# A change to a kernel

A Trainium2 kernel in Tile for eight cores. Each change is traced through the code before it is run; then its result is given, and at the end why.

## The inputs

From the reference program:

~~~python
D_MODEL = 2048
BATCH = 1
SEQ = 512
DEPTH = 1
DIFF_HEADS = 8
DIFF_D = 64
NSA_HEADS = 8
NSA_KV = 2
NSA_GROUP = NSA_HEADS // NSA_KV
NSA_DK = 128
NSA_DV = 128
CMP_LEN = 32
CMP_STRIDE = 16
CMP_HIDDEN = 256
SLC_LEN = 64
SLC_TOPK = 16
WINDOW = 512
N_BUCKETS = 32
MAX_DISTANCE = 128
D_FF = 5632
CONV_W = 3
Q_BLOCK = 128
EPS = 1e-6
NEG = -1e30
FORCE = 1e30
TINY = 1e-30
DIFF_QK = DIFF_HEADS * 2 * DIFF_D
DIFF_V = DIFF_HEADS * 2 * DIFF_D
NSA_Q = NSA_HEADS * NSA_DK
NSA_K = NSA_KV * NSA_DK
NSA_V = NSA_KV * NSA_DV
N_GATES = NSA_HEADS * 3
SPLIT_SIZES = (DIFF_QK, DIFF_QK, DIFF_V, NSA_Q, NSA_K, NSA_V, NSA_K, NSA_V, NSA_K, NSA_V, N_GATES)
IN_COLS = 2 * DIFF_QK + DIFF_V + NSA_Q + 3 * (NSA_K + NSA_V) + N_GATES
MIX_WIDTH = DIFF_HEADS * 2 * DIFF_D + NSA_HEADS * NSA_DV
kernel_name = 'hybrid_diffattn_nsa_convglu_block'
_drawn_inputs = setup_float32
def setup_float32(seed: int = 0) -> dict:
    key = jax.random.key(0)
    ks = jax.random.split(key, 24)
    f32 = jnp.float32
    def nrm(k, shape, scale):
        return jax.random.normal(k, shape, f32) * scale
    def gain(k, shape):
        return 1.0 + 0.05 * jax.random.normal(k, shape, f32)
    return {
        'x': nrm(ks[0], (BATCH, SEQ, D_MODEL), 1.0),
        'pre_mix_norm': gain(ks[1], (DEPTH, D_MODEL)),
        'w_in': nrm(ks[2], (DEPTH, D_MODEL, IN_COLS), D_MODEL ** -0.5),
        'lambda_q1': nrm(ks[3], (DEPTH, DIFF_D), 0.1),
        'lambda_k1': nrm(ks[4], (DEPTH, DIFF_D), 0.1),
        'lambda_q2': nrm(ks[5], (DEPTH, DIFF_D), 0.1),
        'lambda_k2': nrm(ks[6], (DEPTH, DIFF_D), 0.1),
        'diff_subln': gain(ks[7], (DEPTH, 2 * DIFF_D)),
        'cmp_pos_k': nrm(ks[8], (DEPTH, CMP_LEN, NSA_DK), 0.1),
        'cmp_pos_v': nrm(ks[9], (DEPTH, CMP_LEN, NSA_DV), 0.1),
        'cmp_k_w1': nrm(ks[10], (DEPTH, CMP_LEN * NSA_DK, CMP_HIDDEN), (CMP_LEN * NSA_DK) ** -0.5),
        'cmp_k_w2': nrm(ks[11], (DEPTH, CMP_HIDDEN, NSA_DK), CMP_HIDDEN ** -0.5),
        'cmp_v_w1': nrm(ks[12], (DEPTH, CMP_LEN * NSA_DV, CMP_HIDDEN), (CMP_LEN * NSA_DV) ** -0.5),
        'cmp_v_w2': nrm(ks[13], (DEPTH, CMP_HIDDEN, NSA_DV), CMP_HIDDEN ** -0.5),
        'rel_bias': nrm(ks[14], (N_BUCKETS, DIFF_HEADS + NSA_HEADS), 0.5),
        'w_out': nrm(ks[15], (DEPTH, MIX_WIDTH, D_MODEL), MIX_WIDTH ** -0.5),
        'post_mix_norm': gain(ks[16], (DEPTH, D_MODEL)),
        'pre_ffn_norm': gain(ks[17], (DEPTH, D_MODEL)),
        'w_up': nrm(ks[18], (DEPTH, D_MODEL, 2 * D_FF), D_MODEL ** -0.5),
        'conv_w': nrm(ks[19], (DEPTH, CONV_W, 2 * D_FF), CONV_W ** -0.5),
        'conv_b': nrm(ks[20], (DEPTH, 2 * D_FF), 0.01),
        'w_down': nrm(ks[21], (DEPTH, D_FF, D_MODEL), D_FF ** -0.5),
        'post_ffn_norm': gain(ks[22], (DEPTH, D_MODEL)),
    }
def setup_float32(seed=0):
    import zlib
    import numpy as np
    out = dict(_drawn_inputs(seed))
    spreads = {}
    factors = {'lambda_q2': 8.0, 'cmp_pos_k': 8.0, 'conv_b': 6.92}
    for name, (base, spread) in spreads.items():
        noise = np.random.default_rng([zlib.crc32(name.encode()), seed]).standard_normal(out[name].shape)
        drawn = base * np.exp(spread * noise) if base else spread * noise
        out[name] = __import__('jax').numpy.asarray(drawn.astype(out[name].dtype))
    for name, factor in factors.items():
        out[name] = (out[name] * factor).astype(out[name].dtype)
    return out
def setup_inputs():
    return {k: jnp.asarray(v).astype(jnp.bfloat16) for k, v in setup_float32(0).items()}
~~~

## The kernel

This version passes the check below.

~~~python
import math
import numpy as np
import ml_dtypes
import concourse.bass as bass
from concourse import mybir
BF = mybir.dt.bfloat16
F32 = mybir.dt.float32
AF = mybir.ActivationFunctionType
OP = mybir.AluOpType
AX = mybir.AxisListType
GROUPS = [list(range(8))]
ALL = ("core_a", "core_b", "hbm")
D = 2048
EPS = 1e-6
TINY = 1e-30
GC = math.sqrt(2.0 / math.pi)
NEG = -1e30
LAM_INIT = 0.8 - 0.6 * math.exp(-0.0)
def input_shard_spec():
    return {
        "w_down": (None, None, ALL),
        "w_out": (None, None, ALL),
        "post_mix_norm": (None, ALL),
        "pre_ffn_norm": (None, ALL),
        "post_ffn_norm": (None, ALL),
        "cmp_k_w1": (None, "hbm", None),
        "cmp_v_w1": (None, "hbm", None),
    }
def _bucket_table():
    n = np.arange(512)
    nf = np.maximum(n, 1).astype(np.float32)
    large = 16 + (np.log(nf / np.float32(16)) / np.float32(math.log(8.0)) * np.float32(16)).astype(np.int32)
    large = np.minimum(large, 31)
    b = np.where(n < 16, n, large)
    e = np.zeros((33, 640), np.float32)
    for t in range(640):
        delta = 511 - t
        if delta < 0:
            e[32, t] = 1.0
        else:
            e[b[delta], t] = 1.0
    return e
def kernel(tc, ins, outs):
    nc = tc.nc
    bf16 = ml_dtypes.bfloat16
    out = outs[0]
    ident_d = nc.inline_tensor(np.eye(128, dtype=np.float32).astype(bf16), name="ident_c")
    identf_d = nc.inline_tensor(np.eye(128, dtype=np.float32), name="identf_c")
    flip_d = nc.inline_tensor(np.eye(128, dtype=np.float32)[::-1].copy().astype(bf16), name="flip_c")
    onehot_d = nc.inline_tensor(_bucket_table().astype(bf16), name="onehot_c")
    q = np.arange(512)
    c_end = np.arange(31) * 16 + 31
    cm = (c_end[None, :] <= q[:, None]).astype(np.float32).reshape(4, 128, 31).transpose(1, 0, 2)
    cmask_d = nc.inline_tensor(np.ascontiguousarray(cm), name="cmask_c")
    def ag(dst, src, pattern, stream):
        with tc.collective(replica_groups=GROUPS, shared_outs=[dst], sems=1, stream=stream) as cc:
            (recv,) = cc.sems
            inc = cc.remote_dma_broadcast_einops(dst, src, remote_sem=recv, repeat=pattern)
            cc.wait_inc(recv, inc, acquire=[dst])
    from contextlib import ExitStack
    es = ExitStack()
    with es:
        per = es.enter_context(tc.sbuf_pool(name="per", bufs=1))
        psa = es.enter_context(tc.psum_pool(name="psa", bufs=4))
        psb = es.enter_context(tc.psum_pool(name="psb", bufs=4))
        dram = es.enter_context(tc.tile_pool(name="dram", bufs=1, space=bass.MemoryType.DRAM))
        def bank_a(shape, dt=F32):
            return psa.tile(shape, dt, name="a", tag="a")
        def bank_b(shape, dt=F32):
            return psb.tile(shape, dt, name="b", tag="b")
        pid = nc.sync.partition_id()
        r4 = pid % 4
        grp = pid // 4
        x = ins["x"]
        w_in = ins["w_in"]
        ident = per.tile([128, 128], BF, name="ident")
        identf = per.tile([128, 128], F32, name="identf")
        flip = per.tile([128, 128], BF, name="flip")
        onehot = per.tile([33, 640], BF, name="onehot")
        cmask = per.tile([128, 4, 31], F32, name="cmask")
        onesf = per.tile([128, 128], F32, name="onesf")
        mhalf = per.tile([128, 4], F32, name="mhalf")
        wout = per.tile([128, 16, 256], BF, name="wout")
        wu = per.tile([128, 16, 1408], BF, name="wu")
        xres = per.tile([128, 4, 256], BF, name="xres")
        g1b = per.tile([128, 256], BF, name="g1b")
        g2b = per.tile([128, 256], BF, name="g2b")
        g3b = per.tile([128, 256], BF, name="g3b")
        dqT = per.tile([128, 512], BF, name="dqT")
        dkT = per.tile([128, 512], BF, name="dkT")
        nqT = per.tile([128, 512], BF, name="nqT")
        dv = per.tile([128, 4, 128], BF, name="dv")
        gates = per.tile([128, 4, 3], F32, name="gates")
        kvx = per.tile([128, 8, 512], BF, name="kvx")
        cxx = per.tile([128, 8, 64], BF, name="cxx")
        w2 = per.tile([128, 2, 2, 128], BF, name="w2")
        bt = [per.tile([128, 512], F32, name="bt%d" % h) for h in range(2)]
        vs = per.tile([128, 4, 128], BF, name="vs")
        vw = per.tile([128, 4, 128], BF, name="vw")
        kcT = per.tile([128, 31], BF, name="kcT")
        vc = per.tile([31, 128], BF, name="vc")
        pcT = per.tile([32, 4, 128], BF, name="pcT")
        ssx = per.tile([128, 4], F32, name="ssx")
        rs = per.tile([128, 4], F32, name="rs")
        rsh = per.tile([128, 4], F32, name="rsh")
        rsb = per.tile([128, 512], F32, name="rsb")
        gcol = per.tile([128, 18], F32, name="gcol")
        convc = per.tile([128, 4, 12], F32, name="convc")
        neglam = per.tile([128, 1], F32, name="neglam")
        coef = per.tile([128, 4, 4], F32, name="coef")
        posT = per.tile([128, 2, 2, 16], F32, name="posT")
        hid = per.tile([128, 2, 2, 31], BF, name="hid")
        pa_ = ExitStack()
        pb_ = ExitStack()
        p1 = pa_.enter_context(tc.sbuf_pool(name="p1", bufs=1))
        p1b = pb_.enter_context(tc.sbuf_pool(name="p1b", bufs=1, side="right"))
        E = mybir.EngineType
        with tc.manual_schedule(engines={E.PE, E.DVE, E.Activation, E.SP}):
            xr = [p1.tile([128, D], BF, name="xr%d" % t) for t in range(4)]
            wA = p1.tile([128, 16, 512], BF, name="wA")
            scr = p1.tile([128, D], BF, name="scr")
            grow = p1.tile([17, 128], BF, name="grow")
            prow = p1.tile([64, 128], BF, name="prow")
            tabs = p1.tile([33, 2], BF, name="tabs")
            rrow = p1.tile([2, 640], BF, name="rrow")
            hank = [p1.tile([128, 512], BF, name="hank%d" % h) for h in range(2)]
            lamp = p1.tile([128, 2, 64], F32, name="lamp")
            dgf = p1.tile([128, 4, 128], F32, name="dgf")
            xT = p1b.tile([128, 16, 512], BF, name="xT")
            wB = p1b.tile([128, 16, 260], BF, name="wB")
            w1 = p1b.tile([128, 2, 16, 256], BF, name="w1")
            exch = p1b.tile([128, 512], BF, name="exch")
            cxo = p1b.tile([128, 64], BF, name="cxo")
            cmpT = p1b.tile([128, 512], BF, name="cmpT")
            blk = p1b.tile([128, 31, 16], BF, name="blk")
            pos_sel = p1b.tile([128, 16], F32, name="pos_sel")
            crow = p1b.tile([11, 4, 128], BF, name="crow")
            lamv = p1b.tile([128, 4, 64], BF, name="lamv")
            lams = p1b.tile([128, 2], F32, name="lams")
            rdram = dram.tile([2, 640], BF, name="rdram")
            nc.sync.dma_start(out=ident[:], in_=ident_d[:, :])
            nc.sync.dma_start(out=grow[0:16, :], in_=ins["pre_mix_norm"][0, :].rearrange("(k p) -> k p", p=128))
            nc.sync.dma_start(out=grow[16:17, :], in_=ins["diff_subln"][0:1, :])
            for t in range(4):
                nc.sync.dma_start(out=xr[t][:], in_=x[0, t * 128:(t + 1) * 128, :])
            def load_w(dst, c0, n, k0, k1, src0):
                nc.sync.dma_start(
                    out=dst[:, k0:k1, c0:c0 + n],
                    in_=w_in[0, k0 * 128:k1 * 128, bass.ds(src0, n)].rearrange("(k p) c -> p k c", p=128))
            cmp_col = 4096 + (r4 // 2) * 256 + grp * 128
            swa_col = 4608 + r4 * 256 + grp * 128
            for k0 in range(0, 16, 4):
                load_w(wA, 0, 128, k0, k0 + 4, cmp_col)
                load_w(wA, 128, 128, k0, k0 + 4, swa_col)
                load_w(wA, 256, 128, k0, k0 + 4, pid * 128)
                load_w(wA, 384, 128, k0, k0 + 4, 1024 + pid * 128)
            gpid = nc.gpsimd.partition_id()
            nc.vector.memset(tabs[32:33, :], NEG)
            nc.gpsimd.dma_start(out=tabs[0:32, 0:1], in_=ins["rel_bias"][:, bass.ds(gpid, 1)])
            nc.gpsimd.dma_start(out=tabs[0:32, 1:2], in_=ins["rel_bias"][:, bass.ds(gpid + 8, 1)])
            nc.gpsimd.dma_start(out=onehot[:], in_=onehot_d[:, :])
            nc.gpsimd.dma_start(out=identf[:], in_=identf_d[:, :])
            nc.gpsimd.dma_start(out=prow[0:32, :], in_=ins["cmp_pos_k"][0])
            nc.gpsimd.dma_start(out=prow[32:64, :], in_=ins["cmp_pos_v"][0])
            nc.gpsimd.dma_start(out=flip[:], in_=flip_d[:, :])
            for i, nm in enumerate(("lambda_q1", "lambda_k1", "lambda_q2", "lambda_k2")):
                nc.gpsimd.dma_start(out=lamv[:, i, :], in_=ins[nm][0:1, :].broadcast_to([128, 64]))
            for (dst, src) in ((crow[:, 0:3, :], ins["conv_w"][0]), (crow[:, 3:4, :], ins["conv_b"])):
                s3 = src.rearrange("j (a c) -> j a c", a=2)
                for a in range(2):
                    nc.gpsimd.dma_start(out=dst[a * 5:a * 5 + 5], in_=s3[:, a, bass.ds(gpid * 704, 640)].rearrange("j (i p) -> i j p", p=128))
                nc.gpsimd.dma_start(out=dst[10:11].rearrange("i j (a p) -> i j a p", a=2), in_=s3[:, :, bass.ds(gpid * 704 + 640, 64)].rearrange("j a (i p) -> i j a p", p=64))
            nc.vector.memset(onesf[:], 1.0)
            nc.vector.memset(mhalf[:], -0.5)
            nc.vector.memset(cxo[:, 62:64], 0.0)
            def w1_load(h):
                nc.sync.dma_start(out=w1[:, h // 2, (h % 2) * 8:(h % 2) * 8 + 8, :],
                                  in_=ins["cmp_v_w1" if h >= 2 else "cmp_k_w1"][0, (h % 2) * 1024:(h % 2) * 1024 + 1024, :].rearrange("(l p) h -> p l h", p=128))
            tp = bank_b([128, 18], BF)
            nc.tensor.transpose(tp[:, 0:17], grow[:], ident[0:17, 0:17])
            nc.vector.tensor_copy(gcol[:, 0:17], tp[:, 0:17])
            nc.vector.tensor_scalar(out=gcol[:, 17:18], in0=gcol[:, 16:17], scalar1=1.0 - LAM_INIT, scalar2=None, op0=OP.mult)
            for t in range(4):
                for kb in range(4):
                    tp = bank_b([128, 4, 128], BF)
                    for j in range(4):
                        k = kb * 4 + j
                        nc.tensor.transpose(tp[:, j, :], xr[t][:, k * 128:(k + 1) * 128], ident[:])
                    if kb % 2 == 0:
                        nc.vector.tensor_tensor(
                            out=xT[:, kb * 4:kb * 4 + 4, t * 128:(t + 1) * 128], in0=tp[:],
                            in1=gcol[:, kb * 4:kb * 4 + 4].unsqueeze(2).broadcast_to([128, 4, 128]), op=OP.mult)
                    else:
                        for j in range(4):
                            k = kb * 4 + j
                            nc.scalar.activation(xT[:, k, t * 128:(t + 1) * 128], tp[:, j, :], AF.Copy, scale=gcol[:, k:k + 1])
            acc = [bank_a([128, 512]) for _ in range(4)]
            def pass1(k0, k1):
                for k in range(k0, k1):
                    for c in range(4):
                        nc.tensor.matmul(acc[c][:], wA[:, k, c * 128:(c + 1) * 128], xT[:, k, :], start=k == 0, stop=k == 15)
            pass1(0, 4)
            for h0, hn in ((0, 512), (512, 128)):
                tp = bank_b([2, 512])
                nc.tensor.matmul(tp[:, 0:hn], tabs[:], onehot[:, h0:h0 + hn], start=True, stop=True)
                nc.vector.tensor_copy(rrow[:, h0:h0 + hn], tp[:, 0:hn])
            for k0 in range(0, 16, 8):
                load_w(wB, 0, 128, k0, k0 + 8, 3072 + pid * 128)
            w1_load(0)
            nc.sync.dma_start(out=rdram[:], in_=rrow[:])
            w1_load(1)
            for h in range(2):
                src = rdram[h:h + 1, :]
                hk = bass.AP(src.tensor, src.offset, [[1, 128], [1, 512]])
                nc.sync.dma_start(out=hank[h][:], in_=hk)
            w1_load(2)
            w1_load(3)
            for k0 in range(0, 16, 8):
                load_w(wB, 128, 128, k0, k0 + 8, 2048 + pid * 128)
                load_w(wB, 256, 3, k0, k0 + 8, 5632 + pid * 3)
            nc.sync.dma_start(out=cmask[:], in_=cmask_d[:, :, :])
            nc.sync.dma_start(out=w2[:, 0, :, :], in_=ins["cmp_k_w2"][0].rearrange("(h p) c -> p h c", p=128))
            nc.sync.dma_start(out=w2[:, 1, :, :], in_=ins["cmp_v_w2"][0].rearrange("(h p) c -> p h c", p=128))
            for k0 in range(0, 16, 2):
                nc.sync.dma_start(out=wout[:, k0:k0 + 2, :], in_=ins["w_out"][0, k0 * 128:(k0 + 2) * 128, :].rearrange("(k p) c -> p k c", p=128))
            nc.sync.dma_start(out=xres[:], in_=x[0, :, bass.ds(pid * 256, 256)].rearrange("(t p) c -> p t c", p=128))
            nc.sync.dma_start(out=g1b[:], in_=ins["post_mix_norm"][0:1, :].broadcast_to([128, 256]))
            nc.sync.dma_start(out=g2b[:], in_=ins["pre_ffn_norm"][0:1, :].broadcast_to([128, 256]))
            nc.sync.dma_start(out=g3b[:], in_=ins["post_ffn_norm"][0:1, :].broadcast_to([128, 256]))
            wup = ins["w_up"][0].rearrange("k (a c) -> k a c", a=2)
            for k in range(16):
                rows = slice(k * 128, (k + 1) * 128)
                for a in range(2):
                    nc.sync.dma_start(out=wu[:, k, a * 704:a * 704 + 448], in_=wup[rows, a, bass.ds(pid * 704, 448)])
                nc.sync.dma_start(out=wu[:, k, :].rearrange("p (a c) -> p a c", a=2)[:, :, 448:704],
                                  in_=wup[rows, :, bass.ds(pid * 704 + 448, 256)])
            for t in range(4):
                nc.scalar.activation(scr[:], xr[t][:], AF.Square, accum_out=ssx[:, t:t + 1])
            pass1(4, 12)
            tp = bank_b([128, 64], BF)
            nc.tensor.transpose(tp[:], prow[:], ident[0:64, 0:64])
            nc.vector.tensor_copy(posT[:], tp[:].rearrange("p (a b l) -> p a b l", a=2, b=2))
            vpid = nc.vector.partition_id()
            nc.vector.tensor_copy(pos_sel[:], posT[:].rearrange("p a b l -> p (a b) l")[:, bass.ds(vpid % 4, 1), :].rearrange("p a l -> p (a l)"))
            nc.vector.tensor_scalar(out=rs[:], in0=ssx[:], scalar1=1.0 / D, scalar2=EPS, op0=OP.mult, op1=OP.add)
            nc.gpsimd.tensor_tensor(out=rs[:], in0=rs[:], in1=mhalf[:], op=OP.pow)
            nc.vector.tensor_scalar(out=rsh[:], in0=rs[:], scalar1=0.5, scalar2=None, op0=OP.mult)
            for t in range(4):
                nc.vector.tensor_scalar(out=dgf[:, t, :], in0=identf[:], scalar1=rs[:, t:t + 1], scalar2=None, op0=OP.mult)
            pass1(12, 15)
            rp = bank_b([128, 512])
            for t in range(4):
                nc.tensor.matmul(rp[:, t * 128:(t + 1) * 128], onesf[:], dgf[:, t, :], start=True, stop=True)
            nc.vector.tensor_copy(rsb[:], rp[:])
            pass1(15, 16)
            tpid = nc.tensor.partition_id()
            kvsel = (tpid // 2) % 2
            tgrp = tpid // 4
            nc.vector.tensor_tensor(out=exch[:], in0=acc[1][:], in1=rsb[:], op=OP.mult)
            ag(kvx[:], exch[:], "R p f -> S p R f", "kv")
            nc.vector.scalar_tensor_tensor(out=dqT[:], in0=acc[2][:], scalar=0.125, in1=rsb[:], op0=OP.mult, op1=OP.mult)
            nc.vector.tensor_tensor(out=dkT[:], in0=acc[3][:], in1=rsb[:], op=OP.mult)
            nc.vector.tensor_tensor(out=cmpT[:], in0=acc[0][:], in1=rsb[:], op=OP.mult)
            c3 = cmpT[:].rearrange("p (c l) -> p c l", l=16)
            nc.vector.tensor_tensor(
                out=blk[:], in0=c3[:, bass.ds(vpid % 2, 31), :],
                in1=pos_sel[:].unsqueeze(1).broadcast_to([128, 31, 16]), op=OP.add)
            nqp = bank_a([128, 512])
            for k in range(16):
                nc.tensor.matmul(nqp[:], wB[:, k, 0:128], xT[:, k, :], start=k == 0, stop=k == 15)
            for h in range(2):
                tp = bank_b([128, 512])
                nc.tensor.matmul(tp[:], flip[:], hank[h][:], start=True, stop=True)
                nc.scalar.copy(bt[h][:], tp[:])
            nc.vector.scalar_tensor_tensor(out=nqT[:], in0=nqp[:], scalar=128.0 ** -0.5, in1=rsb[:], op0=OP.mult, op1=OP.mult)
            nc.vector.tensor_tensor(out=lamp[:], in0=lamv[:, 0:4:2, :], in1=lamv[:, 1:4:2, :], op=OP.mult)
            nc.vector.tensor_reduce(out=lams[:], in_=lamp[:], axis=AX.X, op=OP.add)
            tp = bank_b([128, 4, 12], BF)
            for j in range(4):
                nc.tensor.transpose(tp[:, j, 0:11], crow[:, j, :], ident[0:11, 0:11])
            nc.vector.tensor_copy(convc[:, :, 0:11], tp[:, :, 0:11])
        pa_.close()
        at = es.enter_context(tc.sbuf_pool(name="at", bufs=2, reuse_waits="tile"))
        hpre = at.tile([128, 2, 62], F32, name="hpre", bufs=1)
        hsq = at.tile([128, 2, 62], F32, name="hsq", bufs=1)
        lc = at.tile([128, 4, 31], F32, name="lc", bufs=1)
        cneg = at.tile([128, 4, 31], F32, name="cneg", bufs=1)
        pc = at.tile([128, 4, 32], BF, name="pc", bufs=1)
        cst = at.tile([128, 3, 4], F32, name="cst", bufs=1)
        nc.gpsimd.tensor_scalar(out=cneg[:], in0=cmask[:], scalar1=1.0, scalar2=-NEG, op0=OP.subtract, op1=OP.mult)
        nc.scalar.activation(lams[:], lams[:], AF.Exp)
        nc.vector.tensor_scalar(out=lams[:, 0:1], in0=lams[:, 0:1], scalar1=LAM_INIT, scalar2=None, op0=OP.add)
        nc.vector.tensor_tensor(out=neglam[:], in0=lams[:, 1:2], in1=lams[:, 0:1], op=OP.subtract)
        nc.vector.memset(coef[:, :, 0:1], 1.0)
        nc.vector.tensor_copy(coef[:, :, 1:2], neglam[:].unsqueeze(1).broadcast_to([128, 4, 1]))
        def compress():
            hp = bank_b([128, 2, 32])
            for h in range(2):
                for l in range(16):
                    nc.tensor.matmul(hp[:, h, 0:31], w1[:, bass.ds(kvsel, 1), l, h * 128:(h + 1) * 128].rearrange("p a m -> p (a m)"),
                                     blk[:, :, l], start=l == 0, stop=l == 15)
            nc.vector.tensor_copy(cxo[:, 0:62].rearrange("p (h c) -> p h c", h=2), hp[:, :, 0:31])
            ag(cxx[:], cxo[:], "R p f -> S p R f", "cx")
        def dv_mm(t):
            dvp = bank_b([128, 132])
            for k in range(16):
                nc.tensor.matmul(dvp[:, 0:131], xT[:, k, t * 128:(t + 1) * 128], wB[:, k, 128:259], start=k == 0, stop=k == 15)
            nc.scalar.activation(dv[:, t, :], dvp[:, 0:128], AF.Copy, scale=rs[:, t:t + 1])
            nc.scalar.activation(gates[:, t, :], dvp[:, 128:131], AF.Tanh, scale=rsh[:, t:t + 1])
        def kv(i, c0, n):
            return kvx[:].rearrange("p (g i) f -> p g i f", g=2)[:, bass.ds(tgrp, 1), i, c0:c0 + n].rearrange("p g f -> p (g f)")
        ggrp = gpid // 4
        def gate_fin(t0, t1):
            nc.vector.tensor_scalar(out=gates[:, t0:t1, :], in0=gates[:, t0:t1, :], scalar1=0.5, scalar2=0.5, op0=OP.mult, op1=OP.add)
            nc.vector.tensor_copy(coef[:, t0:t1, 2:4], gates[:, t0:t1, 1:3])
        def kv_prep():
            for (src, dst) in ((1, vs), (3, vw)):
                tp = bank_b([128, 4, 128], BF)
                for t in range(4):
                    nc.tensor.transpose(tp[:, t, :], kv(src, t * 128, 128), ident[:])
                nc.scalar.copy(dst[:], tp[:])
        def cmp_kv():
            c4 = cxx[:].rearrange("p (g a b) f -> p g a b f", g=2, a=2)
            nc.gpsimd.tensor_tensor(out=hpre[:], in0=c4[:, bass.ds(ggrp, 1), :, 0, 0:62].rearrange("p g a f -> p (g a) f"), in1=c4[:, bass.ds(ggrp, 1), :, 1, 0:62].rearrange("p g a f -> p (g a) f"), op=OP.add)
            nc.gpsimd.tensor_tensor(out=hsq[:], in0=hpre[:], in1=hpre[:], op=OP.mult)
            nc.gpsimd.tensor_scalar(out=hsq[:], in0=hsq[:], scalar1=GC * 0.044715, scalar2=GC, op0=OP.mult, op1=OP.add)
            nc.gpsimd.tensor_tensor(out=hsq[:], in0=hsq[:], in1=hpre[:], op=OP.mult)
            nc.scalar.activation(hsq[:], hsq[:], AF.Tanh)
            nc.gpsimd.tensor_scalar(out=hsq[:], in0=hsq[:], scalar1=0.5, scalar2=0.5, op0=OP.mult, op1=OP.add)
            nc.gpsimd.tensor_tensor(out=hid[:].rearrange("p a h c -> p a (h c)"), in0=hsq[:], in1=hpre[:], op=OP.mult)
            cp = bank_b([128, 32])
            for h in range(2):
                nc.tensor.matmul(cp[:, 0:31], w2[:, 0, h, :], hid[:, 0, h, :], start=h == 0, stop=h == 1)
            nc.vector.tensor_copy(kcT[:], cp[:, 0:31])
            cp = bank_b([31, 128])
            for h in range(2):
                nc.tensor.matmul(cp[:], hid[:, 1, h, :], w2[:, 1, h, :], start=h == 0, stop=h == 1)
            nc.vector.tensor_copy(vc[:], cp[:])
        def cmp_att():
            lp = bank_b([128, 4, 32])
            for t in range(4):
                nc.tensor.matmul(lp[:, t, 0:31], nqT[:, t * 128:(t + 1) * 128], kcT[:], start=True, stop=True)
            nc.vector.tensor_tensor(out=lc[:], in0=lp[:, :, 0:31], in1=cneg[:], op=OP.add)
            nc.vector.tensor_reduce(out=cst[:, 0, :], in_=lc[:], axis=AX.X, op=OP.max)
            nc.vector.tensor_tensor(out=lc[:], in0=lc[:], in1=cst[:, 0, :].unsqueeze(2).broadcast_to([128, 4, 31]), op=OP.subtract)
            nc.scalar.activation(lc[:], lc[:], AF.Exp)
            nc.vector.tensor_tensor(out=lc[:], in0=lc[:], in1=cmask[:], op=OP.mult)
            nc.vector.tensor_reduce(out=cst[:, 1, :], in_=lc[:], axis=AX.X, op=OP.add)
            nc.vector.tensor_scalar(out=cst[:, 1, :], in0=cst[:, 1, :], scalar1=TINY, scalar2=None, op0=OP.max)
            nc.vector.reciprocal(out=cst[:, 1, :], in_=cst[:, 1, :])
            nc.vector.tensor_tensor(out=cst[:, 2, :], in0=cst[:, 1, :], in1=gates[:, :, 0], op=OP.mult)
            nc.vector.tensor_tensor(out=pc[:, :, 0:31], in0=lc[:], in1=cst[:, 2, :].unsqueeze(2).broadcast_to([128, 4, 31]), op=OP.mult)
        def cmp_tr():
            tp = bank_b([32, 4, 128], BF)
            for t in range(4):
                nc.tensor.transpose(tp[0:31, t, :], pc[:, t, 0:31], ident[:])
            nc.vector.tensor_copy(pcT[0:31], tp[0:31])
        att = [dict() for _ in range(4)]
        def scores(t, h):
            nk = (t + 1) * 128
            qs = slice(t * 128, (t + 1) * 128)
            A = att[t]
            lsum = at.tile([128, 2], F32, name="lsum%d" % h)
            nmx = at.tile([128, 2], F32, name="nmx%d" % h)
            cc = at.tile([128, 2], F32, name="cc%d" % h)
            A["ps%d" % h] = ps = [at.tile([128, 512], BF, name="p%d" % m, bufs=2) for m in (2 * h, 2 * h + 1)]
            A["dg%d" % h] = dg = [at.tile([128, 128], BF, name="dg%d" % m, bufs=2) for m in (2 * h, 2 * h + 1)]
            sps = []
            for i in range(2):
                sp = bank_a([128, 512])
                sps.append(sp)
                if h == 0:
                    rows = slice(i * 64, i * 64 + 64)
                    nc.tensor.matmul(sp[:, 0:nk], dqT[rows, qs], dkT[rows, 0:nk], start=True, stop=True)
                else:
                    nc.tensor.matmul(sp[:, 0:nk], nqT[:, qs], kv(2 * i, 0, nk), start=True, stop=True)
            for i in range(2):
                sn = sps[i]
                A["ttr%d" % h] = nc.vector.tensor_tensor_reduce(out=sn[:, 0:nk], in0=sps[i][:, 0:nk], in1=bt[h][:, 384 - t * 128:512],
                                               scale=-1.0, scalar=3.0e38, op0=OP.add, op1=OP.min, accum_out=nmx[:, i:i + 1])
                nc.scalar.activation(ps[i][:, 0:nk], sn[:, 0:nk], AF.Exp, bias=nmx[:, i:i + 1], scale=-1.0,
                                     accum_out=lsum[:, i:i + 1])
            A["fin%d" % h] = (lsum, cc)
        def weights(t, h):
            A = att[t]
            lsum, cc = A["fin%d" % h]
            dg = A["dg%d" % h]
            nc.vector.tensor_scalar(out=cc[:], in0=lsum[:], scalar1=TINY, scalar2=None, op0=OP.max)
            nc.vector.reciprocal(out=cc[:], in_=cc[:])
            nc.vector.tensor_tensor(out=cc[:], in0=cc[:], in1=coef[:, t, 2 * h:2 * h + 2], op=OP.mult)
            for i in range(2):
                if i == 0:
                    nc.scalar.activation(dg[i][:], ident[:], AF.Copy, scale=cc[:, i:i + 1])
                else:
                    nc.vector.tensor_scalar(out=dg[i][:], in0=ident[:], scalar1=cc[:, i:i + 1], scalar2=None, op0=OP.mult)
        def ptrans(t, srcs, eng):
            pp = bank_b([128, 4, 128])
            for kb in range(t + 1):
                for i, (p, d) in enumerate(srcs):
                    nc.tensor.matmul(pp[:, kb, :], p[:, kb * 128:(kb + 1) * 128], d[:], start=i == 0, stop=i == len(srcs) - 1)
            pt = at.tile([128, 4, 128], BF, name="pt", bufs=4)
            if eng == "act":
                nc.scalar.copy(pt[:, 0:t + 1, :], pp[:, 0:t + 1, :])
            else:
                nc.vector.tensor_copy(pt[:, 0:t + 1, :], pp[:, 0:t + 1, :])
            return pt
        def diff_tr(t):
            A = att[t]
            A["ptd"] = ptrans(t, list(zip(A["ps0"], A["dg0"])), "act")
        def diff_pv(t):
            A = att[t]
            od = bank_b([128, 128])
            for kb in range(t + 1):
                nc.tensor.matmul(od[:], A["ptd"][:, kb, :], dv[:, kb, :], start=kb == 0, stop=kb == t)
            A["ods"] = ods = at.tile([128, 128], BF, name="ods")
            osq = at.tile([128, 128], BF, name="osq", bufs=1)
            sso = at.tile([128, 2], F32, name="sso")
            nc.scalar.activation(osq[:], od[:], AF.Square, accum_out=sso[:, 0:1])
            nc.vector.tensor_copy(ods[:], od[:])
            nc.vector.tensor_scalar(out=sso[:, 1:2], in0=sso[:, 0:1], scalar1=1.0 / 128, scalar2=EPS, op0=OP.mult, op1=OP.add)
            nc.gpsimd.tensor_tensor(out=sso[:, 1:2], in0=sso[:, 1:2], in1=mhalf[:, 0:1], op=OP.pow)
            A["sso"] = sso
        def diff_out(t):
            A = att[t]
            A["mix"] = at.tile([128, 2, 128], BF, name="mix", bufs=4)
            dgo = at.tile([128, 128], BF, name="dgo")
            nc.vector.tensor_scalar(out=dgo[:], in0=ident[:], scalar1=A["sso"][:, 1:2], scalar2=None, op0=OP.mult)
            odt = bank_b([128, 128])
            nc.tensor.matmul(odt[:], A["ods"][:], dgo[:], start=True, stop=True)
            nc.scalar.activation(A["mix"][:, 0, :], odt[:], AF.Copy, scale=gcol[:, 17:18])
        def nsa_tr(t):
            A = att[t]
            A["pts"] = ptrans(t, [(A["ps1"][0], A["dg1"][0])], "act")
            A["ptw"] = ptrans(t, [(A["ps1"][1], A["dg1"][1])], "dve")
        def nsa_pv(t):
            A = att[t]
            on = bank_b([128, 128])
            nc.tensor.matmul(on[:], vc[:], pcT[0:31, t, :], start=True, stop=False)
            for kb in range(t + 1):
                nc.tensor.matmul(on[:], vs[:, kb, :], A["pts"][:, kb, :], start=False, stop=False)
            for kb in range(t + 1):
                nc.tensor.matmul(on[:], vw[:, kb, :], A["ptw"][:, kb, :], start=False, stop=kb == t)
            nc.scalar.copy(A["mix"][:, 1, :], on[:])
            ag(mixA[t][:], A["mix"][:], "R p j f -> S p R j f", "mix%d" % (t % 2))
        def rstd(dst, src):
            nc.vector.tensor_scalar(out=dst, in0=src, scalar1=1.0 / D, scalar2=EPS, op0=OP.mult, op1=OP.add)
            nc.gpsimd.tensor_tensor(out=dst, in0=dst, in1=mhalf[:, 0:1], op=OP.pow)
        def out_mm(t):
            A = att[t]
            y = bank_b([128, 256])
            n = 0
            for j in range(2):
                for R in range(8):
                    nc.tensor.matmul(y[:], mixA[t][:, R, j, :], wout[:, j * 8 + R, :], start=n == 0, stop=n == 15)
                    n += 1
            st = at.tile([128, 4], F32, name="st")
            A["yg"] = yg = at.tile([128, 256], F32, name="yg")
            sc = at.tile([128, 256], BF, name="sc")
            sc2 = at.tile([128, 256], BF, name="sc2", tag="sc")
            nc.gpsimd.memset(st[:, 3:4], 0.0)
            nc.scalar.activation(sc[:], y[:], AF.Square, accum_out=st[:, 0:1])
            nc.vector.tensor_tensor(out=yg[:], in0=y[:], in1=g1b[:], op=OP.mult)
            nc.vector.tensor_tensor_reduce(out=sc2[:], in0=xres[:, t, :], in1=yg[:], scale=2.0, scalar=0.0,
                                           op0=OP.mult, op1=OP.add, accum_out=st[:, 1:2])
            nc.scalar.activation(sc[:], yg[:], AF.Square, accum_out=st[:, 2:3])
            ag(stA[t][:], st[:], "R p f -> S p R f", "st%d" % (t % 2))
        def out_norm(t):
            yg = att[t]["yg"]
            tot = at.tile([128, 4], F32, name="tot")
            r12 = at.tile([128, 2], F32, name="r12")
            nc.vector.tensor_reduce(out=tot[:], in_=stA[t][:].rearrange("p r f -> p f r"), axis=AX.X, op=OP.add)
            rstd(r12[:, 0:1], tot[:, 0:1])
            nc.vector.scalar_tensor_tensor(out=tot[:, 3:4], in0=tot[:, 2:3], scalar=r12[:, 0:1], in1=tot[:, 1:2], op0=OP.mult, op1=OP.add)
            nc.vector.scalar_tensor_tensor(out=tot[:, 3:4], in0=tot[:, 3:4], scalar=r12[:, 0:1], in1=ssx[:, t:t + 1], op0=OP.mult, op1=OP.add)
            rstd(r12[:, 1:2], tot[:, 3:4])
            nc.vector.scalar_tensor_tensor(out=x2[:, t, :], in0=yg[:], scalar=r12[:, 0:1], in1=xres[:, t, :], op0=OP.mult, op1=OP.add)
            att[t]["h2"] = h2 = at.tile([128, 256], BF, name="h2")
            nc.vector.scalar_tensor_tensor(out=h2[:], in0=x2[:, t, :], scalar=r12[:, 1:2], in1=g2b[:], op0=OP.mult, op1=OP.mult)
        def out_send(t):
            h2 = att[t]["h2"]
            tp = bank_b([128, 2, 128], BF)
            for j in range(2):
                nc.tensor.transpose(tp[:, j, :], h2[:, j * 128:(j + 1) * 128], ident[:])
            h2l = at.tile([128, 2, 128], BF, name="h2l")
            nc.vector.tensor_copy(h2l[:], tp[:])
            ag(h2T[:, :, 2 + t * 128:2 + (t + 1) * 128], h2l[:], "R p j f -> S p (R j) f", "h%d" % (t % 2))
        actA = [None] * 4
        def up_proj(t):
            rhs = slice(t * 128, t * 128 + 130)
            act = at.tile([128, 6, 128], BF, name="act", bufs=2)
            gat = at.tile([128, 512], BF, name="gat", tag="p0")
            upt = at.tile([128, 512], BF, name="upt", tag="p1")
            rst = at.tile([128, 512], BF, name="rst", tag="p2")
            def conv(idx, dst):
                u = bank_a([128, 130])
                for k in range(16):
                    if idx < 10:
                        c0 = idx * 128 if idx < 5 else 704 + (idx - 5) * 128
                        nc.tensor.matmul(u[:], wu[:, k, c0:c0 + 128], h2T[:, k, rhs], start=k == 0, stop=k == 15)
                    else:
                        nc.tensor.matmul(u[0:64, :], wu[:, k, 640:704], h2T[:, k, rhs], start=k == 0, stop=k == 15)
                        nc.tensor.matmul(u[64:128, :], wu[:, k, 1344:1408], h2T[:, k, rhs], start=k == 0, stop=k == 15)
                cv = at.tile([128, 128], F32, name="cv", bufs=4)
                nc.scalar.activation(cv[:], u[:, 2:130], AF.Identity, bias=convc[:, 3, idx:idx + 1], scale=convc[:, 2, idx:idx + 1])
                nc.vector.scalar_tensor_tensor(out=cv[:], in0=u[:, 1:129], scalar=convc[:, 1, idx:idx + 1], in1=cv[:], op0=OP.mult, op1=OP.add)
                nc.vector.scalar_tensor_tensor(out=dst, in0=u[:, 0:128], scalar=convc[:, 0, idx:idx + 1], in1=cv[:], op0=OP.mult, op1=OP.add)
            for i in range(4):
                conv(i, gat[:, i * 128:(i + 1) * 128])
                yield
                conv(5 + i, upt[:, i * 128:(i + 1) * 128])
                yield
            nc.scalar.activation(gat[:], gat[:], AF.Gelu_apprx_tanh)
            nc.vector.tensor_tensor(out=act[:, 0:4, :].rearrange("p i f -> p (i f)"), in0=gat[:], in1=upt[:], op=OP.mult)
            conv(4, rst[:, 0:128])
            nc.scalar.activation(rst[:, 0:128], rst[:, 0:128], AF.Gelu_apprx_tanh)
            yield
            conv(9, rst[:, 128:256])
            nc.vector.tensor_tensor(out=act[:, 4, :], in0=rst[:, 0:128], in1=rst[:, 128:256], op=OP.mult)
            yield
            conv(10, rst[:, 256:384])
            nc.scalar.activation(rst[64:128, 384:512], rst[0:64, 256:384], AF.Gelu_apprx_tanh)
            nc.vector.tensor_tensor(out=act[64:128, 5, :], in0=rst[64:128, 384:512], in1=rst[64:128, 256:384], op=OP.mult)
            nc.gpsimd.memset(act[0:64, 5, :], 0.0)
            actA[t] = p2.tile([128, 8, 6, 128], BF, name="actA", tag="actA", bufs=2)
            ag(actA[t][:], act[:], "R p i f -> S p R i f", "act%d" % (t % 2))
        def down_proj(t):
            y = bank_b([128, 256])
            n = 0
            for R in range(8):
                for i in range(5):
                    nc.tensor.matmul(y[:], actA[t][:, R, i, :], wd[:, R, i, :], start=n == 0, stop=False)
                    n += 1
            for R in range(8):
                nc.tensor.matmul(y[:], actA[t][64:128, R, 5, :], wdr[64:128, R, :], start=False, stop=R == 7)
            st = at.tile([128, 4], F32, name="st3")
            yg = at.tile([128, 256], F32, name="yg3", tag="yg")
            sc = at.tile([128, 256], BF, name="sc")
            nc.gpsimd.memset(st[:, 1:4], 0.0)
            nc.scalar.activation(sc[:], y[:], AF.Square, accum_out=st[:, 0:1])
            nc.vector.tensor_tensor(out=yg[:], in0=y[:], in1=g3b[:], op=OP.mult)
            stB = p2.tile([128, 8, 4], F32, name="stB", tag="stB", bufs=2)
            ag(stB[:], st[:], "R p f -> S p R f", "st%d" % (t % 2))
            tot = at.tile([128, 2], F32, name="tot3")
            nc.vector.tensor_reduce(out=tot[:, 0:1], in_=stB[:, :, 0], axis=AX.X, op=OP.add)
            rstd(tot[:, 1:2], tot[:, 0:1])
            fo = at.tile([128, 256], BF, name="fo")
            nc.vector.scalar_tensor_tensor(out=fo[:], in0=yg[:], scalar=tot[:, 1:2], in1=x2[:, t, :], op0=OP.mult, op1=OP.add)
            fin = p2.tile([128, 8, 256], BF, name="fin", tag="fin", bufs=2)
            ag(fin[:], fo[:], "R p f -> S p R f", "fin%d" % (t % 2))
            nc.sync.dma_start(out=out[0, t * 128:(t + 1) * 128, :], in_=fin[:].rearrange("p r f -> p (r f)"))
        def run(g):
            for _ in g:
                pass
        with tc.manual_schedule(engines={E.PE}):
            scores(0, 0)
            compress()
            dv_mm(0)
            gate_fin(0, 1)
            kv_prep()
            scores(0, 1)
            weights(0, 0)
            diff_tr(0)
            scores(1, 0)
            dv_mm(1)
            weights(0, 1)
            diff_pv(0)
            nsa_tr(0)
            dv_mm(2)
            weights(1, 0)
            diff_tr(1)
            diff_out(0)
            dv_mm(3)
            gate_fin(1, 4)
            pb_.close()
            p2 = es.enter_context(tc.sbuf_pool(name="p2", bufs=1, side="right", reuse_waits="tile"))
            wd = p2.tile([128, 8, 5, 256], BF, name="wd")
            wdr = p2.tile([128, 8, 256], BF, name="wdr")
            h2T = p2.tile([128, 16, 514], BF, name="h2T")
            x2 = p2.tile([128, 4, 256], F32, name="x2")
            wdn = ins["w_down"][0]
            for R in range(8):
                for i0, i1 in ((0, 2), (2, 4), (4, 5)):
                    nc.sync.dma_start(out=wd[:, R, i0:i1, :], in_=wdn[R * 704 + i0 * 128:R * 704 + i1 * 128, :].rearrange("(i p) c -> p i c", p=128))
            for R0 in range(0, 8, 4):
                nc.sync.dma_start(out=wdr[64:128, R0:R0 + 4, :], in_=wdn.rearrange("(r q) c -> q r c", q=704)[640:704, R0:R0 + 4])
            mixA = [p2.tile([128, 8, 2, 128], BF, name="mixA%d" % t) for t in range(4)]
            stA = [p2.tile([128, 8, 4], F32, name="stA%d" % t) for t in range(4)]
            nc.gpsimd.memset(h2T[:, :, 0:2], 0.0)
            cmp_kv()
            cmp_att()
            scores(1, 1)
            diff_pv(1)
            scores(2, 0)
            weights(1, 1)
            nsa_tr(1)
            cmp_tr()
            nsa_pv(0)
            diff_out(1)
            weights(2, 0)
            diff_tr(2)
            nsa_pv(1)
            scores(2, 1)
            diff_pv(2)
            scores(3, 0)
            weights(2, 1)
            nsa_tr(2)
            diff_out(2)
            out_mm(0)
            nsa_pv(2)
            scores(3, 1)
            weights(3, 0)
            diff_tr(3)
            out_mm(1)
            diff_pv(3)
            with tc.issue_after(att[3]["ttr1"].ins):
                out_norm(0)
            weights(3, 1)
            nsa_tr(3)
            out_send(0)
            diff_out(3)
            nsa_pv(3)
            out_mm(2)
            out_norm(1)
            out_send(1)
            u0 = up_proj(0)
            next(u0)
            next(u0)
            out_mm(3)
            next(u0)
            out_norm(2)
            next(u0)
            next(u0)
            out_send(2)
            next(u0)
            next(u0)
            out_norm(3)
            next(u0)
            out_send(3)
            run(u0)
            run(up_proj(1))
            down_proj(0)
            run(up_proj(2))
            down_proj(1)
            run(up_proj(3))
            down_proj(2)
            down_proj(3)
~~~

## The check

Each version is built for the chip and then run in the instruction-level simulator with its race detector on. The run must end, and the outputs must be finite and agree with the reference within bounds. A version can fail by a data race, a semaphore race, a deadlock, NaN or inf, wrong values, a read of memory that it has not written, or a refusal by the build. The simulator fills memory that was never written with NaN and refuses most reads of bytes that still belong to an earlier tile. Tile gives a tile its slot at its first write; tiles of one tag take their slots in the order in which the code first writes them, while other ready work may be reordered; a deadlock over slots is found when the kernel is built. The race detector takes semaphore waits and drains, with what follows from them, as order. Queue order serves between TensorE's matmuls and transposes, except in the row-tile case below; on another engine it does not order a compute instruction's write after an earlier compute instruction's read, whatever the distance. It also counts as data races, when nothing orders them, two engines on one PSUM bank and 32-partition quadrant, reads included; two matmuls from different row tiles of one tiling mode into one bank and quadrant; and two Pool instructions in which different Q7 cores both read or both write the same 16 partitions, the cores being counted from each operand's start partition. A wait on an engine's compute instruction covers its earlier compute instructions. Most reads of SBUF or PSUM bytes last written under another tensor's name are refused, padding included.

## Change 1, to the kernel above

~~~diff
--- before.py
+++ after.py
@@ -256,18 +256,27 @@
             tpid = nc.tensor.partition_id()
             kvsel = (tpid // 2) % 2
             tgrp = tpid // 4
-            nc.vector.tensor_tensor(out=exch[:], in0=acc[1][:], in1=rsb[:], op=OP.mult)
-            ag(kvx[:], exch[:], "R p f -> S p R f", "kv")
-            nc.vector.scalar_tensor_tensor(out=dqT[:], in0=acc[2][:], scalar=0.125, in1=rsb[:], op0=OP.mult, op1=OP.mult)
-            nc.vector.tensor_tensor(out=dkT[:], in0=acc[3][:], in1=rsb[:], op=OP.mult)
             nc.vector.tensor_tensor(out=cmpT[:], in0=acc[0][:], in1=rsb[:], op=OP.mult)
             c3 = cmpT[:].rearrange("p (c l) -> p c l", l=16)
             nc.vector.tensor_tensor(
                 out=blk[:], in0=c3[:, bass.ds(vpid % 2, 31), :],
                 in1=pos_sel[:].unsqueeze(1).broadcast_to([128, 31, 16]), op=OP.add)
+            nc.vector.tensor_tensor(out=exch[:], in0=acc[1][:], in1=rsb[:], op=OP.mult)
+            ag(kvx[:], exch[:], "R p f -> S p R f", "kv")
+            nc.vector.scalar_tensor_tensor(out=dqT[:], in0=acc[2][:], scalar=0.125, in1=rsb[:], op0=OP.mult, op1=OP.mult)
+            nc.vector.tensor_tensor(out=dkT[:], in0=acc[3][:], in1=rsb[:], op=OP.mult)
             nqp = bank_a([128, 512])
-            for k in range(16):
-                nc.tensor.matmul(nqp[:], wB[:, k, 0:128], xT[:, k, :], start=k == 0, stop=k == 15)
+            for k in range(8):
+                nc.tensor.matmul(nqp[:], wB[:, k, 0:128], xT[:, k, :], start=k == 0, stop=False)
+            hp = bank_b([128, 2, 32])
+            for h in range(2):
+                for l in range(16):
+                    nc.tensor.matmul(hp[:, h, 0:31], w1[:, bass.ds(kvsel, 1), l, h * 128:(h + 1) * 128].rearrange("p a m -> p (a m)"),
+                                     blk[:, :, l], start=l == 0, stop=l == 15)
+            nc.vector.tensor_copy(cxo[:, 0:62].rearrange("p (h c) -> p h c", h=2), hp[:, :, 0:31])
+            ag(cxx[:], cxo[:], "R p f -> S p R f", "cx")
+            for k in range(8, 16):
+                nc.tensor.matmul(nqp[:], wB[:, k, 0:128], xT[:, k, :], start=False, stop=k == 15)
             for h in range(2):
                 tp = bank_b([128, 512])
                 nc.tensor.matmul(tp[:], flip[:], hank[h][:], start=True, stop=True)
@@ -293,14 +302,6 @@
         nc.vector.tensor_tensor(out=neglam[:], in0=lams[:, 1:2], in1=lams[:, 0:1], op=OP.subtract)
         nc.vector.memset(coef[:, :, 0:1], 1.0)
         nc.vector.tensor_copy(coef[:, :, 1:2], neglam[:].unsqueeze(1).broadcast_to([128, 4, 1]))
-        def compress():
-            hp = bank_b([128, 2, 32])
-            for h in range(2):
-                for l in range(16):
-                    nc.tensor.matmul(hp[:, h, 0:31], w1[:, bass.ds(kvsel, 1), l, h * 128:(h + 1) * 128].rearrange("p a m -> p (a m)"),
-                                     blk[:, :, l], start=l == 0, stop=l == 15)
-            nc.vector.tensor_copy(cxo[:, 0:62].rearrange("p (h c) -> p h c", h=2), hp[:, :, 0:31])
-            ag(cxx[:], cxo[:], "R p f -> S p R f", "cx")
         def dv_mm(t):
             dvp = bank_b([128, 132])
             for k in range(16):
@@ -309,7 +310,7 @@
             nc.scalar.activation(gates[:, t, :], dvp[:, 128:131], AF.Tanh, scale=rsh[:, t:t + 1])
         def kv(i, c0, n):
             return kvx[:].rearrange("p (g i) f -> p g i f", g=2)[:, bass.ds(tgrp, 1), i, c0:c0 + n].rearrange("p g f -> p (g f)")
-        ggrp = gpid // 4
+        vgrp = vpid // 4
         def gate_fin(t0, t1):
             nc.vector.tensor_scalar(out=gates[:, t0:t1, :], in0=gates[:, t0:t1, :], scalar1=0.5, scalar2=0.5, op0=OP.mult, op1=OP.add)
             nc.vector.tensor_copy(coef[:, t0:t1, 2:4], gates[:, t0:t1, 1:3])
@@ -321,13 +322,13 @@
                 nc.scalar.copy(dst[:], tp[:])
         def cmp_kv():
             c4 = cxx[:].rearrange("p (g a b) f -> p g a b f", g=2, a=2)
-            nc.gpsimd.tensor_tensor(out=hpre[:], in0=c4[:, bass.ds(ggrp, 1), :, 0, 0:62].rearrange("p g a f -> p (g a) f"), in1=c4[:, bass.ds(ggrp, 1), :, 1, 0:62].rearrange("p g a f -> p (g a) f"), op=OP.add)
-            nc.gpsimd.tensor_tensor(out=hsq[:], in0=hpre[:], in1=hpre[:], op=OP.mult)
-            nc.gpsimd.tensor_scalar(out=hsq[:], in0=hsq[:], scalar1=GC * 0.044715, scalar2=GC, op0=OP.mult, op1=OP.add)
-            nc.gpsimd.tensor_tensor(out=hsq[:], in0=hsq[:], in1=hpre[:], op=OP.mult)
+            nc.vector.tensor_tensor(out=hpre[:], in0=c4[:, bass.ds(vgrp, 1), :, 0, 0:62].rearrange("p g a f -> p (g a) f"), in1=c4[:, bass.ds(vgrp, 1), :, 1, 0:62].rearrange("p g a f -> p (g a) f"), op=OP.add)
+            nc.vector.tensor_tensor(out=hsq[:], in0=hpre[:], in1=hpre[:], op=OP.mult)
+            nc.vector.tensor_scalar(out=hsq[:], in0=hsq[:], scalar1=GC * 0.044715, scalar2=GC, op0=OP.mult, op1=OP.add)
+            nc.vector.tensor_tensor(out=hsq[:], in0=hsq[:], in1=hpre[:], op=OP.mult)
             nc.scalar.activation(hsq[:], hsq[:], AF.Tanh)
-            nc.gpsimd.tensor_scalar(out=hsq[:], in0=hsq[:], scalar1=0.5, scalar2=0.5, op0=OP.mult, op1=OP.add)
-            nc.gpsimd.tensor_tensor(out=hid[:].rearrange("p a h c -> p a (h c)"), in0=hsq[:], in1=hpre[:], op=OP.mult)
+            nc.vector.tensor_scalar(out=hsq[:], in0=hsq[:], scalar1=0.5, scalar2=0.5, op0=OP.mult, op1=OP.add)
+            nc.vector.tensor_tensor(out=hid[:].rearrange("p a h c -> p a (h c)"), in0=hsq[:], in1=hpre[:], op=OP.mult)
             cp = bank_b([128, 32])
             for h in range(2):
                 nc.tensor.matmul(cp[:, 0:31], w2[:, 0, h, :], hid[:, 0, h, :], start=h == 0, stop=h == 1)
@@ -348,9 +349,9 @@
             nc.vector.tensor_reduce(out=cst[:, 1, :], in_=lc[:], axis=AX.X, op=OP.add)
             nc.vector.tensor_scalar(out=cst[:, 1, :], in0=cst[:, 1, :], scalar1=TINY, scalar2=None, op0=OP.max)
             nc.vector.reciprocal(out=cst[:, 1, :], in_=cst[:, 1, :])
+        def cmp_tr():
             nc.vector.tensor_tensor(out=cst[:, 2, :], in0=cst[:, 1, :], in1=gates[:, :, 0], op=OP.mult)
             nc.vector.tensor_tensor(out=pc[:, :, 0:31], in0=lc[:], in1=cst[:, 2, :].unsqueeze(2).broadcast_to([128, 4, 31]), op=OP.mult)
-        def cmp_tr():
             tp = bank_b([32, 4, 128], BF)
             for t in range(4):
                 nc.tensor.transpose(tp[0:31, t, :], pc[:, t, 0:31], ident[:])
@@ -404,6 +405,10 @@
             else:
                 nc.vector.tensor_copy(pt[:, 0:t + 1, :], pp[:, 0:t + 1, :])
             return pt
+        def get_mix(t):
+            if "mix" not in att[t]:
+                att[t]["mix"] = at.tile([128, 2, 128], BF, name="mix", bufs=4)
+            return att[t]["mix"]
         def diff_tr(t):
             A = att[t]
             A["ptd"] = ptrans(t, list(zip(A["ps0"], A["dg0"])), "act")
@@ -422,12 +427,12 @@
             A["sso"] = sso
         def diff_out(t):
             A = att[t]
-            A["mix"] = at.tile([128, 2, 128], BF, name="mix", bufs=4)
             dgo = at.tile([128, 128], BF, name="dgo")
             nc.vector.tensor_scalar(out=dgo[:], in0=ident[:], scalar1=A["sso"][:, 1:2], scalar2=None, op0=OP.mult)
             odt = bank_b([128, 128])
             nc.tensor.matmul(odt[:], A["ods"][:], dgo[:], start=True, stop=True)
-            nc.scalar.activation(A["mix"][:, 0, :], odt[:], AF.Copy, scale=gcol[:, 17:18])
+            mix = get_mix(t)
+            nc.scalar.activation(mix[:, 0, :], odt[:], AF.Copy, scale=gcol[:, 17:18])
         def nsa_tr(t):
             A = att[t]
             A["pts"] = ptrans(t, [(A["ps1"][0], A["dg1"][0])], "act")
@@ -440,8 +445,10 @@
                 nc.tensor.matmul(on[:], vs[:, kb, :], A["pts"][:, kb, :], start=False, stop=False)
             for kb in range(t + 1):
                 nc.tensor.matmul(on[:], vw[:, kb, :], A["ptw"][:, kb, :], start=False, stop=kb == t)
-            nc.scalar.copy(A["mix"][:, 1, :], on[:])
-            ag(mixA[t][:], A["mix"][:], "R p j f -> S p R j f", "mix%d" % (t % 2))
+            mix = get_mix(t)
+            nc.scalar.copy(mix[:, 1, :], on[:])
+        def mix_send(t):
+            ag(mixA[t][:], att[t]["mix"][:], "R p j f -> S p R j f", "mix%d" % (t % 2))
         def rstd(dst, src):
             nc.vector.tensor_scalar(out=dst, in0=src, scalar1=1.0 / D, scalar2=EPS, op0=OP.mult, op1=OP.add)
             nc.gpsimd.tensor_tensor(out=dst, in0=dst, in1=mhalf[:, 0:1], op=OP.pow)
@@ -553,19 +560,21 @@
                 pass
         with tc.manual_schedule(engines={E.PE}):
             scores(0, 0)
-            compress()
             dv_mm(0)
             gate_fin(0, 1)
             kv_prep()
             scores(0, 1)
             weights(0, 0)
-            diff_tr(0)
             scores(1, 0)
             dv_mm(1)
+            diff_tr(0)
+            cmp_kv()
             weights(0, 1)
+            nsa_tr(0)
             diff_pv(0)
-            nsa_tr(0)
+            cmp_att()
             dv_mm(2)
+            scores(1, 1)
             weights(1, 0)
             diff_tr(1)
             diff_out(0)
@@ -586,39 +595,42 @@
             mixA = [p2.tile([128, 8, 2, 128], BF, name="mixA%d" % t) for t in range(4)]
             stA = [p2.tile([128, 8, 4], F32, name="stA%d" % t) for t in range(4)]
             nc.gpsimd.memset(h2T[:, :, 0:2], 0.0)
-            cmp_kv()
-            cmp_att()
-            scores(1, 1)
-            diff_pv(1)
-            scores(2, 0)
             weights(1, 1)
             nsa_tr(1)
             cmp_tr()
             nsa_pv(0)
+            mix_send(0)
+            diff_pv(1)
+            scores(2, 0)
+            nsa_pv(1)
             diff_out(1)
+            mix_send(1)
+            scores(2, 1)
             weights(2, 0)
             diff_tr(2)
-            nsa_pv(1)
-            scores(2, 1)
+            with tc.high_priority():
+                out_mm(0)
+            weights(2, 1)
+            nsa_tr(2)
             diff_pv(2)
             scores(3, 0)
-            weights(2, 1)
-            nsa_tr(2)
+            nsa_pv(2)
             diff_out(2)
-            out_mm(0)
-            nsa_pv(2)
+            mix_send(2)
             scores(3, 1)
+            with tc.high_priority():
+                out_mm(1)
             weights(3, 0)
             diff_tr(3)
-            out_mm(1)
-            diff_pv(3)
             with tc.issue_after(att[3]["ttr1"].ins):
                 out_norm(0)
+            out_send(0)
             weights(3, 1)
+            diff_pv(3)
             nsa_tr(3)
-            out_send(0)
             diff_out(3)
             nsa_pv(3)
+            mix_send(3)
             out_mm(2)
             out_norm(1)
             out_send(1)
~~~

### Trace

1. The hunks, in diff order.
   - First manual block: `cmpT`/`blk` move ahead of `exch`, `dqT`, `dkT`. `nqp` is split into k 0–7 and 8–15, with the compress matmuls (`hp`, tag "b"), the `cxo` copy and `ag(cxx…,"cx")` between.
   - `compress()` is removed. `ggrp` becomes `vgrp = vpid // 4`.
   - `cmp_kv` elementwise work goes from Pool to DVE (`hpre`, `hsq`, `hid`).
   - The gate multiply and `pc` write go from `cmp_att` to `cmp_tr`.
   - `get_mix` is added; `mix` (tag "mix", 4 slots) may first be written in `nsa_pv`. `mix_send` is split off.
   - Call order changes: `cmp_kv`, `cmp_att`, `scores(1,1)` go before `pb_.close()`; later stages are permuted; `tc.high_priority()` wraps `out_mm(0)` and `out_mm(1)`; `out_send(0)` goes before `diff_pv(3)`.

2. Does the split `nqp` accumulation survive the `hp` groups in between? `start=k == 0` clears only on the first matmul of `nqp`, which sits in a psa bank. `hp` sits in a psb bank. The Trainium skill's PSUM page says a first matmul clears the written bits of its own bank only, so k=8 (`start=False`) adds onto k=0..7 and k=15 stops. Inside `hp`, h=0 runs l=0..15 to the end before h=1 clears bits. Nothing more is added to h=0's columns, and its data stays. Values hold.

3. Can the first block cycle, with PE, DVE, ACT and SP in program order? DVE: `cmpT`, `blk`, `exch`, `dqT`, `dkT`, `hp` copy, `nqT`. PE: `nqp` 0–7 needs one psa slot, freed once `cmpT` has read `acc[0]`. Then `hp` needs `blk` (done earlier on DVE) and `w1`, whose four `w1_load` calls are on SP before. The `hp` copy needs only `hp`; `nqT` needs k=15, which PE reaches without further DVE work. There is no cycle.

4. Are the bytes that `ag(cxx…)` sends written? `cxo[:, 62:64]` gets its memset near the start and `cxo[:, 0:62]` the `hp` copy: 2×31 = 62. `w1` is all written: h=0..3 fill [0,0:8], [0,8:16], [1,0:8], [1,8:16]. `kvsel` is set on PE above the new use. `pos_sel`, the other input of `blk`, is set between `pass1(4,12)` and `pass1(12,15)`. The stream "cx" still has one collective. Complete.

5. `cmp_kv` on DVE: `c4[:, bass.ds(vgrp,1), :, 0, 0:62]` gives [128,2,62], matching `hpre` [128,2,62]. `vpid` is a vector-engine value, as in `bass.ds(vpid % 4, 1)`; core 5 gives group 1, the same as `ggrp`. All operands are SBUF and start at partition 0, so the two-input quadrant warning does not apply. mult, add and the two-op tensor_scalar are ordinary DVE operations, and `hid` in bf16 is an elementwise output, not an accumulation. Tile tracks the ACT Tanh in the middle. Legal.

6. Does `cmp_att` now run before its gates exist? The only reader, `in1=gates[:, :, 0]`, moved into `cmp_tr`. That call follows `gate_fin(1, 4)`, which follows `dv_mm(3)`; t=0 was finished by `gate_fin(0, 1)`. `lc` and `cst[:,1,:]` are not rewritten between. `kcT` and `vc` come from `cmp_kv`, called before `cmp_att`. `nqT` is from the first block. The move is consistent.

7. `mix`: t=0 is first written in `diff_out(0)`, t=1 in `nsa_pv(1)`, then `diff_out(1)` fills half 0 and `mix_send(1)` follows. For t=2 and t=3 both halves are also written before `mix_send`. Four tiles, four slots, so no reuse.

8. Scores slots. Tags p0/p1 have 2 slots: `scores(2,0)` needs t=0's, read last by `diff_tr(0)`, earlier on PE; `scores(3,0)` needs `diff_tr(1)`, earlier. For p2/p3, `scores(2,1)` needs `nsa_tr(0)` and `scores(3,1)` needs `nsa_tr(1)`, both earlier. `dg` follows the same readers: `weights(2,0)` after `diff_tr(0)`, `weights(2,1)` after `nsa_tr(0)`. `lsum`: `scores(2,0)` after `weights(0,0)`, `scores(3,1)` after `weights(1,1)`. psa holds two pairs; a pair is freed by exps whose output slots are free, as just shown.

9. Tag "pt", 4 slots. Writes: ptd0→s0, pts0→s1, ptw0→s2; `diff_pv(0)` frees s0. ptd1 and pts1 take s3 and s0. ptw1 is then a fifth: pts0 and ptw0 wait on `nsa_pv(0)`, ptd1 on `diff_pv(1)`, all after `nsa_tr(1)` on PE. Is this a deadlock? The write of ptw1 is `nc.vector.tensor_copy(pt…)`; PE itself only fills `pp` in psb. With one psb slot held by that `pp`, PE goes on to `cmp_tr`'s `tp` and `nsa_pv(0)`'s `on`, with three slots left. `pcT`'s copy and the `pc` operations are DVE work of other tags. DVE is not in `engines={E.PE}` here, so ready work may pass the blocked copy. `nsa_pv(0)` reads pts0, ptw0, `pcT`, `vc` and none of t=1, so it ends and frees s1 and s2; ptw1 proceeds. A wait rather than a cycle, resting on DVE being free to reorder.

10. Later pt: `diff_pv(1)` and `nsa_pv(1)` come before `diff_tr(2)`, so ptd2, pts2, ptw2 find slots. `nsa_pv(2)` comes before `diff_tr(3)`. `diff_pv(3)` comes before `nsa_tr(3)`. No further excess.

11. `ods` and `sso`, 2 slots: `diff_pv(2)` after `diff_out(0)`, `diff_pv(3)` after `diff_out(1)`. `yg`: `out_mm(2)` after `out_norm(0)`, `out_mm(3)` after `out_norm(1)`.

12. `issue_after(att[3]["ttr1"].ins)`: `scores(3,1)` precedes it, so the key exists. `out_send(0)`'s transposes wait on `out_norm(0)`, hence on `ttr1`, whose PE input is earlier; `out_norm(0)` also needs `stA[0]`, sent by `out_mm(0)`, earlier. `high_priority` leaves PE order in place and changes the rank of other work only; tag order is kept. `out_mm(0)` needs `mix_send(0)` from every core, and its inputs lie earlier in each identical program.

13. Is anything of p1b used after `pb_.close()`? `w1`, `blk`, `cxo` are now used earlier; `xT` and `wB` end with `dv_mm(3)`, before the close. `cmp_kv` and `cmp_att`, moved ahead of it, use only `per` and `at` tiles. `mixA` and `stA` are created before the first `mix_send`.

14. Weighing: shapes, values and write-before-read all hold, and the semaphores are Tile's. The riskiest new access is the ptw1 copy, closed by `engines={E.PE}`, which lets `nsa_pv(0)` release its slots. The forecast is that the version passes, the remaining doubt being a slot deadlock at build.

Verdict before the run: it passes the check (chance of passing: 80 in 100).

### Result

The version passed the check.

## Why change 1 passed

A near version read memory that it had not written, or went out of bounds:

~~~text
concourse.bass_interp.WorkerFailure: Worker process crashed during simulation: 1 (exit code 1), 2 (exit code 1), 3 (exit code 1), 4 (exit code 1), 5 (exit code 1), 6 (exit code 1), 7 (exit code 1), 8 (exit code 1)
Worker 1 raised RuntimeError: Attempt to read data for sbuf tensor gates_124 (id: 23) accessed memory that's partially uninitialized
(The other workers' errors are in this exception's `raised`, and on stderr.)
~~~

From that version to this one:

~~~diff
--- before.py
+++ after.py
@@ -350,7 +350,7 @@
             nc.vector.tensor_scalar(out=cst[:, 1, :], in0=cst[:, 1, :], scalar1=TINY, scalar2=None, op0=OP.max)
             nc.vector.reciprocal(out=cst[:, 1, :], in_=cst[:, 1, :])
+        def cmp_tr():
             nc.vector.tensor_tensor(out=cst[:, 2, :], in0=cst[:, 1, :], in1=gates[:, :, 0], op=OP.mult)
             nc.vector.tensor_tensor(out=pc[:, :, 0:31], in0=lc[:], in1=cst[:, 2, :].unsqueeze(2).broadcast_to([128, 4, 31]), op=OP.mult)
-        def cmp_tr():
             tp = bank_b([32, 4, 128], BF)
             for t in range(4):
~~~

The easiest break was the early call of `cmp_att()`. In the new order it runs after `diff_pv(0)`, when `dv_mm(2)` and `dv_mm(3)` have not yet been called, so only columns t=0 and t=1 of `gates` have been written by `nc.scalar.activation(gates[:, t, :], …)`. The multiply `in1=gates[:, :, 0]` reads all four.

The line that keeps it right is the position of `def cmp_tr():` above that multiply. `cmp_tr()` is called after `dv_mm(3)` and `gate_fin(1, 4)`, so all four columns are written and finished. What stays in `cmp_att` uses only `lc`, `cst`, `cneg`, `cmask`, `nqT`, `kcT` and its own PSUM tile `lp`.

The near version differs in that one line's place: its multiply stands in `cmp_att`. Its message, "sbuf tensor gates_124 … partially uninitialized", fits exactly: some columns written, the others not. The rule comes from the check's text and the message: a DVE multiply's read of memory that was never written is refused. Tile orders a read only after writes already traced, so a later-called writer gives no wait.

The other moves hold too: `hp` has its own "b" bank beside the open `nqp` group, and `blk` and `w1` are produced ahead of the compress matmuls.

On a chip. No chip run of this version is shown, and a pass in the simulator leaves that open.

The trace in hindsight. The forecast was right. Step 6 decided it: it asked whether `cmp_att` precedes its gates and closed on the move into `cmp_tr`, which is what the near version lacks.

Step 9 holds on a recount: five tiles, ptd1, pts0, ptw0, pts1 and ptw1, want the four slots of "pt", and `nsa_pv(0)`, which reads no t=1 tile, frees two of them. Step 13 is too narrow in "use only `per` and `at` tiles": `cmp_kv` and `cmp_att` also use the PSUM tiles `cp` and `lp` from `bank_b`. Neither is in p1b, so its answer stands.

Steps 9 and 14 rested on DVE reordering; the pass settles the slot-deadlock doubt at build.

To carry over. When a stage is called earlier, check each tile it reads over its full extent against writers called later; a tile filled slice by slice, such as `gates`, can be only partly written at the new place.
